# A change to a kernel

A Trainium2 kernel in raw Bass. Each change is traced through the code before it is run; then its result is given, and at the end why.

## The inputs

From the reference program:

~~~python
D_MODEL = 1024
BATCH = 1
SEQ = 512
DEPTH = 2
DEC_BATCH = 8
DEC_SEQ = 16
PAST_LEN = 512
CHUNK = 64
WINDOW = 128
N_WIN_CHUNKS = WINDOW // CHUNK
HEAD_DIM = 64
HEADS_A = 8
KV_HEADS_A = 2
GROUP = HEADS_A // KV_HEADS_A
SWA_SCALE = HEAD_DIM ** -0.5
HEADS_B = 8
Q_LORA = 384
KV_LORA = 128
NOPE_DIM = 64
ROPE_DIM = 32
V_DIM = 64
MLA_SCALE = (NOPE_DIM + ROPE_DIM) ** -0.5
ROPE_THETA = 10000.0
Q_BLOCK = 128
IN_SPLITS = (HEADS_A * HEAD_DIM, KV_HEADS_A * HEAD_DIM, KV_HEADS_A * HEAD_DIM, Q_LORA, KV_LORA, ROPE_DIM)
IN_W = sum(IN_SPLITS)
NUM_BUCKETS = 32
MAX_DIST = 128
D_FF = 2816
CONV_W = 3
ALPHA = (2 * DEPTH) ** 0.25
BETA = (8 * DEPTH) ** -0.25
LN_EPS = 1e-5
RMS_EPS = 1e-6
kernel_name = 'hybrid_swa_mla_convglu_stream_step'
f32 = jnp.float32
_drawn_inputs = setup_inputs
def setup_inputs(seed: int = 0) -> dict:
    key = jax.random.key(seed)
    ks = iter(jax.random.split(key, 32))
    def nrm(shape, scale):
        return jax.random.normal(next(ks), shape, f32) * scale
    L = DEPTH
    return {
        'x_prompt': nrm((BATCH, SEQ, D_MODEL), 1.0),
        'x_sample': nrm((DEC_BATCH, DEC_SEQ, D_MODEL), 1.0),
        'cache_swa_k': nrm((L, DEC_BATCH, WINDOW, KV_HEADS_A, HEAD_DIM), 1.0),
        'cache_swa_v': nrm((L, DEC_BATCH, WINDOW, KV_HEADS_A, HEAD_DIM), 1.0),
        'cache_mla_ckv': nrm((L, DEC_BATCH, PAST_LEN, KV_LORA), 1.0),
        'cache_mla_krope': nrm((L, DEC_BATCH, PAST_LEN, ROPE_DIM), 1.0),
        'state_conv': nrm((L, DEC_BATCH, CONV_W - 1, D_FF), 1.0),
        'rel_bias': nrm((NUM_BUCKETS, HEADS_A), 0.5),
        'w_in': nrm((L, D_MODEL, IN_W), D_MODEL ** -0.5),
        'attn_sinks': nrm((L, HEADS_A), 1.0),
        'q_norm': 1.0 + nrm((L, Q_LORA), 0.02),
        'w_uq': nrm((L, Q_LORA, HEADS_B, NOPE_DIM + ROPE_DIM), Q_LORA ** -0.5),
        'kv_norm': 1.0 + nrm((L, KV_LORA), 0.02),
        'w_uk': nrm((L, KV_LORA, HEADS_B, NOPE_DIM), KV_LORA ** -0.5),
        'w_uv': nrm((L, KV_LORA, HEADS_B, V_DIM), KV_LORA ** -0.5),
        'w_proj_a': nrm((L, HEADS_A * HEAD_DIM, D_MODEL), (HEADS_A * HEAD_DIM) ** -0.5),
        'w_proj_b': nrm((L, HEADS_B * V_DIM, D_MODEL), (HEADS_B * V_DIM) ** -0.5),
        'w_gate': nrm((L, D_MODEL, 2 * D_MODEL), D_MODEL ** -0.5),
        'b_gate': nrm((L, 2 * D_MODEL), 0.02),
        'w_out': nrm((L, D_MODEL, D_MODEL), D_MODEL ** -0.5 * BETA),
        'ln1_g': 1.0 + nrm((L, D_MODEL), 0.02),
        'ln1_b': nrm((L, D_MODEL), 0.02),
        'w_up': nrm((L, D_MODEL, 2 * D_FF), D_MODEL ** -0.5),
        'conv_w': nrm((L, CONV_W, D_FF), CONV_W ** -0.5),
        'conv_b': nrm((L, D_FF), 0.02),
        'w_down': nrm((L, D_FF, D_MODEL), D_FF ** -0.5 * BETA),
        'ln2_g': 1.0 + nrm((L, D_MODEL), 0.02),
        'ln2_b': nrm((L, D_MODEL), 0.02),
    }
def setup_inputs(seed=0):
    import zlib
    import numpy as np
    out = dict(_drawn_inputs(seed))
    spreads = {}
    factors = {'cache_mla_ckv': 2.826,
     'cache_mla_krope': 5.388,
     'rel_bias': 3.221,
     'attn_sinks': 8.0,
     'q_norm': 8.0,
     'kv_norm': 2.977,
     'b_gate': 8.0,
     'conv_b': 8.0}
    for name, (base, spread) in spreads.items():
        noise = np.random.default_rng([zlib.crc32(name.encode()), seed]).standard_normal(out[name].shape)
        drawn = base * np.exp(spread * noise) if base else spread * noise
        out[name] = __import__('jax').numpy.asarray(drawn.astype(out[name].dtype))
    for name, factor in factors.items():
        out[name] = (out[name] * factor).astype(out[name].dtype)
    return out
~~~

## The kernel

This version passes the check below. Parts that the changes do not touch are left out, as marked.

~~~python
from contextlib import ExitStack
import numpy as np
import concourse.bass as bass
from concourse import mybir
F32 = mybir.dt.float32
F32R = mybir.dt.float32r
ALU = mybir.AluOpType
ACT = mybir.ActivationFunctionType
AX = mybir.AxisListType.X
P = 128
DEPTH, D, SEQ, NREQ, TDEC, PAST, CHUNK, WINDOW = 2, 1024, 512, 8, 16, 512, 64, 128
TS = NREQ * TDEC
T = SEQ + TS
HT = T // 2
KD = D // P
HEADS, GROUPS, HD = 8, 2, 64
GH = HEADS // GROUPS
QL, KVL, ROPE, NOPE, VD = 384, 128, 32, 64, 64
KQ = QL // P
DFF, CW = 2816, 3
NF = DFF // P
# ... lines 22 to 27 left out
NEG = -(2.0 ** 100)
NB = SEQ // P
WB = WINDOW + P
# ... lines 31 to 34 left out
Z_W = [2048, 2048, 1024, 2048, 2048, 2048]
UQ_W = [1536, 1536]
SLAB_W = (Z_W + UQ_W + [2048] * KD + [2048] * 4 + [2048] * 4 + [2048] * F1 + [F1 * P] * KD + [2048] * F2 + [F2 * P] * KD)
NS = len(SLAB_W)
S_UQ = len(Z_W)
# ... lines 40 to 45 left out
S_DN2 = S_UP2 + F2
assert NS == S_DN2 + KD and NS % 2 == 0
H_GP = S_GATE
# ... lines 49 to 56 stand in the diff
J_DN1 = J_UP1 + 2 * F1
J_UP2 = J_DN1 + KD
J_DN2 = J_UP2 + 2 * F2
NJ = J_DN2 + KD + 3
JC = 3
# ... lines 62 to 68 stand in the diff
         + [(J_UP2 + 2 * k, J_UP2 + 2 * k + 1) for k in range(F2)] + [(before_norm(J_DN2, k),) * 2 for k in range(KD)])
def low_count(layer, which):
    return 3 + 3 * (2 * layer + which + 1) if layer >= 0 else 3
def half_slab(s, half):
    w = SLAB_W[s % NS]
    return slice(w // 2, w) if half else slice(0, w // 2)
# ... lines 75 to 99 left out
def build(nc, inp, out):
    ctx = ExitStack()
    with ctx:
        def sb(name, shape, dt=F32):
            return ctx.enter_context(nc.sbuf_tensor(name, shape, dt))
        x_hi = sb("x_hi", [P, KD, T], F32R)
        x_lo = sb("x_lo", [P, KD, T], F32R)
        w_raw = sb("w_raw", [P, 2, 2048])
        w_hi = sb("w_hi", [P, 2, 2048], F32R)
        w_lo = sb("w_lo", [P, 2, 2048], F32R)
        ident = sb("ident", [P, P])
        ones = sb("ones", [P, P])
        vec = sb("vec", [P, NV])
        hist = sb("hist", [P, NF, NREQ, CW - 1])
# ... lines 114 to 128 left out
        def place(name, at, shape, dt=F32):
            size = int(np.prod(shape[1:]))
            used[0] = max(used[0], at + size)
            with ExitStack() as s:
                if at:
                    s.enter_context(nc.sbuf_tensor("below_" + name, [P, at], F32))
                return s.enter_context(nc.sbuf_tensor(name, shape, dt))
        y_a = place("y_a", 0, [P, GH, T])
        cq_hi = place("cq_hi", 0, [P, KQ, T], F32R)
        v_t = place("v_t", 3 * T, [P, T])
# ... lines 139 to 141 left out
        q_lat = place("q_lat", o, [P, NREQ, P])
        w_uk = place("w_uk", o, [KVL, 4, P])
        q_nope = place("q_nope", o + 4 * P, [P, 4, TS])
        o += NREQ * P
        KB = NOPE + ROPE + NB
        kb = place("kb", o, [P, HEADS, SEQ])
        cq_sq = place("cq_sq", o, [P, KQ + 1, T])
        rms = place("rms", o + 4 * T, [P, 2, T])
# ... lines 150 to 155 stand in the diff
        cq_lo = place("cq_lo", o, [P, KQ, T], F32R)
        ckvc_t = place("ckvc_t", o, [P, PAST])
        krc_t = place("krc_t", o + PAST, [P, PAST])
# ... lines 159 to 162 left out
        v_tok = place("v_tok", o, [P, NB, P])
        ukc = place("ukc", o, [P, 4, KVL])
# ... lines 165 to 167 left out
        q_rs = packed[ROPE:2 * ROPE, :].rearrange("p (r h n) -> p r h n", r=NREQ, h=HEADS)
# ... lines 169 to 174 left out
        bias_p = place("bias_p", o, [P, HEADS, WB])
        tab_sb = place("tab_sb", o, [HEADS, REL])
        o += HEADS * WB
        probs = place("probs", o, [P, 2, 1024])
        probs_t = place("probs_t", o + 2048, [P, 2, 1024])
        logits = place("logits", o + 4096, [P, 2, HT])
# ... lines 181 to 187 stand in the diff
        third_z = [place("third_z%d" % k, o - NB * HEADS * VD + 1024 * k, [P, 1024], F32R) for k in range(2)]
        third_u = [place("third_u%d" % k, at, [P, 2048], F32R) for k, at in enumerate((o - NB * HEADS * VD, 28 * T))]
        first_hi = place("first_hi", 10 * T, [P, 2048], F32R)
        first_lo = [place("first_lo%d" % k, at, [P, 1024], F32R) for k, at in enumerate((10 * T + 2048, 40 * T))]
# ... lines 192 to 218 left out
        ctx.enter_context(nc.sbuf_tensor("arena", [P, used[0]], F32))
        ps = ctx.enter_context(nc.psum_tensor("ps", [P, 8, 512], F32))
        def sem(name):
            return ctx.enter_context(nc.semaphore(name))
        raw_loaded = [sem("raw_loaded0"), sem("raw_loaded1")]
        raw_free, whi_ready, wlo_ready = sem("raw_free"), sem("whi_ready"), sem("wlo_ready")
        low_made = sem("low_made")
        job_done, job_taken = sem("job_done"), sem("job_taken")
        table_loaded, consts_loaded = sem("table_loaded"), sem("consts_loaded")
        x_loaded = [sem("x_loaded%d" % k) for k in range(4)]
        first_raw = [sem("first_raw%d" % k) for k in range(2)]
        table_done, table_stored, bias_loaded = sem("table_done"), sem("table_stored"), sem("bias_loaded")
        bias_tab, bias_masked = sem("bias_tab"), sem("bias_masked")
        par_loaded = sem("par_loaded")
        sinks_ready = sem("sinks_ready")
        sq_added = sem("sq_added")
# ... lines 235 to 244 stand in the diff
        turned, turned_act, turned_dve, out_done, out_taken = (
            sem("turned"), sem("turned_act"), sem("turned_dve"), sem("out_done"), sem("out_taken"))
        yb_hi_ready, ya_hi_ready, ya_lo_ready = sem("yb_hi_ready"), sem("ya_hi_ready"), sem("ya_lo_ready")
        yb_lo_ready = sem("yb_lo_ready")
        gates_ready, mixed, h_hi_ready, h_lo_ready = sem("gates_ready"), sem("mixed"), sem("h_hi_ready"), sem("h_lo_ready")
        gate_done, gate_taken = sem("gate_done"), sem("gate_taken")
        gate_stored = [sem("gate_stored%d" % k) for k in range(2)]
        gate_loaded = [sem("gate_loaded%d" % k) for k in range(3)]
# ... lines 253 to 262 left out
        ext_ready, conv_ready, gelu_ready, fh_ready, fh_hi_ready, fh_lo_ready = (
            sem("ext_ready"), sem("conv_ready"), sem("gelu_ready"), sem("fh_ready"), sem("fh_hi_ready"),
            sem("fh_lo_ready"))
        ext_clear = sem("ext_clear")
        stored, kv_stored, layer_done = sem("stored"), sem("kv_stored"), sem("layer_done")
        settled = sem("settled")
        y_ready, y_stored = sem("y_ready"), sem("y_stored")
# ... lines 270 to 278 stand in the diff
            return slice(a * HT, (a + 1) * HT)
        def halves(ap):
            return ap.rearrange("p (a n) -> p a n", a=2)
        def pair(n, parts=slice(0, P)):
            k = 2 * (n % 4)
            return ps[parts, k:k + 2, 0:HT]
# ... lines 285 to 288 left out
        def settle(eng):
            eng.sem_inc(settled, 1)
        def turned_copy(u, half):
            kind, i, g = UNITS[u]
            b, bank = u % 2, 4 + half
            if kind == "Ap":
                nk = 1 if i == 0 else 2
                to = probs_t[:, b, :].rearrange("p (k g t q) -> p g t k q", k=2, g=GROUPS, t=2)[:, half, :, 0:nk, :]
                return to, ps[:, bank, :].rearrange("p (t k q) -> p t k q", t=2, k=2)[:, :, 0:nk, :]
            if kind == "As":
                rows = slice(0, TDEC) if half else slice(0, P)
                return probs_t[rows, b, half * P:half * P + P], ps[rows, bank, 0:P]
            if kind == "Bp":
                nk = i + 1
                to = probs_t[:, b, :].rearrange("p (k h q) -> p k h q", k=4, h=2)[:, 0:nk, half, :]
                return to, ps[:, bank, 0:nk * P].rearrange("p (k q) -> p k q", q=P)
# ... lines 305 to 310 stand in the diff
            return t[:, bass.ds(j, 1), :].rearrange("p a n -> p (a n)")
        def row4(t, j):
            if isinstance(j, int):
                return t[:, j]
            return t[:, bass.ds(j, 1)].rearrange("p a r n -> p (a r) n")
        block = ctx.enter_context(nc.Block())
        @block.sync
        def _(sp):
# ... lines 319 to 336 left out
            for layer in range(DEPTH):
# ... lines 338 to 345 left out
                def load_gate(j):
                    sp.wait_ge(raw_free, layer * NS + S_GATE + j + 1)
                    settle(sp)
                    sp.dma_start(w_raw[:, j % 2, :].rearrange("p (a n) -> p a n", a=2),
                                 inp["slabs"][bass.ds(layer * NS_HOST + H_GP + 2 * j, 2), :, 0:KD * P]
                                 .rearrange("a p n -> p a n")).then_inc(raw_loaded[j % 2], 16)
# ... lines 352 to 373 left out
                at = lambda name: inp[name][bass.ds(layer, 1)]
# ... lines 375 to 377 left out
                for a in range(2):
                    sp.wait_ge(xn_lo[a], layer * (2 * KD) + KD)
# ... lines 380 to 386 stand in the diff
                                 ).then_inc(par_loaded, 16)
                if layer == 0:
                    sp.dma_start(bass.AP(mask_dram.tensor, 0, [[P, 2 * NB * NB], [1, P]]),
                                 inp["mask_q"][1:1 + 2 * NB * NB, :]).then_inc(mask_made, 16)
                    sp.wait_ge(bias_tab, 1)
                    sp.dma_start(bass.AP(table_dram.tensor, 0, [[REL, HEADS], [PITCH + 1, P], [1, REL]]),
                                 tab_sb[:].unsqueeze(1).broadcast_to([HEADS, P, REL])).then_inc(table_stored, 16)
                    sp.wait_ge(mask_made, 16)
                    sp.dma_start(bass.AP(mask_dram.tensor, 0, [[SEQ + P, NB], [1, CHUNK]]),
                                 inp["mask_q"][0:1, 0:CHUNK].broadcast_to([NB, CHUNK])).then_inc(mask_made, 16)
                    sp.dma_start(bass.AP(mask_dram.tensor, NB * SEQ + CHUNK, [[SEQ + P, NB], [1, CHUNK]]),
                                 inp["ones"][0:NB, 0:CHUNK]).then_inc(mask_made, 16)
# ... lines 399 to 405 stand in the diff
                    settle(sp)
                    sp.wait_ge(table_stored, 16)
                    settle(sp)
                    for h in range(HEADS):
                        sp.dma_start(bias_s[h * TDEC:(h + 1) * TDEC, :],
                                     bass.AP(table_dram.tensor, h * REL + P - 1, [[PITCH, TDEC], [1, SKEYS]])
                                     ).then_inc(bias_loaded, 16)
# ... lines 413 to 430 left out
                sp.wait_ge(job_taken, layer * NJ + J_VA + 2)
                settle(sp)
                sp.dma_start(out["k"][bass.ds(layer, 1)].rearrange("a p n -> p (a n)"), k_t[:, SEQ - WINDOW:]
                             ).then_inc(kv_stored, 16)
                sp.dma_start(out["v"][bass.ds(layer, 1)].rearrange("a p n -> p (a n)"), v_t[:, SEQ - WINDOW:]
                             ).then_inc(kv_stored, 16)
# ... lines 437 to 455 stand in the diff
                    if r >= 1:
                        sp.wait_ge(out_done, layer * NU + (AS_LAST if r == 1 else BS_UNIT[r - 2]) + 1)
                        settle(sp)
                    row = lambda name: inp[name][bass.ds(layer * NREQ + r, 1)].rearrange("a p n -> p (a n)")
                    sp.dma_start(ckvc[:, r % 2, :], row("ckvc")).then_inc(bs_loaded, 16)
                    sp.dma_start(ckvc_t[:], row("ckvc_t")).then_inc(bs_loaded, 16)
                    sp.dma_start(krc_t[ROPE:2 * ROPE, :], row("krc_t")).then_inc(bs_loaded, 16)
                for c in range(4 * NG):
# ... lines 464 to 469 stand in the diff
                        sp.dma_start(out["kc_keep"][bass.ds(layer, 1)].rearrange("a p r n -> p (a r) n"),
                                     at("kc_t").rearrange("a p r n -> p (a r) n")[:, :, TDEC:]).then_inc(stored, 16)
                        sp.dma_start(out["vc_keep"][bass.ds(layer, 1)].rearrange("a p r n -> p (a r) n"),
                                     at("vc").rearrange("a p r n -> p (a r) n")[TDEC:]).then_inc(stored, 16)
# ... lines 474 to 511 left out
        def _(pool):
# ... lines 513 to 518 left out
            def low(s, slab, layer=0, made=0, other=1, slot=None, at=None):
                slot = s % 2 if slot is None else slot
                for half in range(2):
                    c = half_slab(s, half)
                    if half == other and made:
                        if half == 1:
                            pool.wait_ge(wlo_ready, layer * (2 * NS) + slab * 2 + 1)
                        pool.wait_ge(low_made, made)
                        pool.sem_inc(wlo_ready, 1)
                        continue
                    pool.wait_ge(whi_ready, layer * (2 * NS) + slab * 2 + (half + 1))
                    hi, to = (w_hi[:, slot, c], w_lo[:, slot, c]) if at is None else (at[0][:, c], at[1][half][:])
                    pool.tensor_tensor(to, w_raw[:, s % 2, c], hi.bitcast(F32), ALU.subtract).then_inc(wlo_ready, 1)
                pool.wait_ge(wlo_ready, layer * (2 * NS) + slab * 2 + 2)
                pool.sem_inc(raw_free, 1)
            low(0, 0, made=1, other=0)
            low(1, 1)
            taken_over(2, 0, low_count(-1, 0))
            for layer in range(DEPTH):
                def low_loop(s0, n):
# ... lines 539 to 546 stand in the diff
                low_loop(S_UP1 + 4, F1 // 2 - 2)
                low_loop(S_DN1, KD // 2)
                low_loop(S_UP2, F2 // 2)
# ... lines 550 to 555 left out
        def _(act):
# ... lines 557 to 569 left out
            def root_table():
                A(root_of_one[:], ones[:, 0:1], ACT.Sqrt)
# ... lines 572 to 580 left out
            for layer in range(DEPTH):
                def high(s, i=0, per=0, jper=0, halves_=(0, 1)):
                    slab = s + i * per
                    for half in halves_:
                        act.wait_ge(raw_loaded[s % 2], layer * (NS * 8) + 8 * (slab - s % 2) + 16)
                        if S_GATE <= s - 2 < S_PROJ:
                            act.wait_ge(gate_done, layer * NG + 4 * (s - 2 - S_GATE) + 2 * half + 2)
                        else:
# ... lines 589 to 608 stand in the diff
                high(6)
                for k in range(4):
                    job(J_KN + k)
                    A(kb[0:NOPE, 2 * k, :], ps[0:NOPE, 2 * ((J_KN + k) % 4), :], ACT.Copy).then_inc(kn_even, 1)
# ... lines 613 to 631 stand in the diff
                    act.wait_ge(peak_ready, layer * NU + u + 1)
                    if u >= 2:
                        act.wait_ge(turned, layer * NU + u - 1)
                    if kind == "Ap":
                        n = P if i == 0 else WB
# ... lines 637 to 727 left out
                def norm(which, job0, v_beta, ahead0, ahead1, third=None):
# ... lines 729 to 750 left out
                    if third is not None:
                        to, s = third
# ... lines 753 to 829 left out
        def _(dve):
# ... lines 831 to 838 left out
            TT, TSC, STT = dve.tensor_tensor, dve.tensor_scalar, dve.scalar_tensor_tensor
# ... lines 840 to 862 left out
            for layer in range(DEPTH):
                restart()
                def job(n):
                    dve.wait_ge(job_done, layer * NJ + JC + n + 1)
                def take(n, to, src=None):
                    job(n)
                    dve.tensor_copy(to, pair(n) if src is None else src).then_inc(job_taken, 1)
                for k in range(KQ):
                    take(J_CQ + k, halves(cqz[:, k, :]))
                take(J_CKV, halves(ckv_t[:]))
                for k in range(KQ - 1):
                    dve.wait_ge(sq_ready, layer * (KQ + 1) + KQ)
# ... lines 875 to 884 stand in the diff
                TSC(nsink_p[:], sink_p[:], -1.0, None, ALU.mult).then_inc(sinks_ready, 1)
                TSC(nsink_s[:], sink_s[:], -1.0, None, ALU.mult).then_inc(sinks_ready, 1)
                def take_queries(n, to, streams):
                    job(n)
                    src = pair(n)
                    dve.tensor_copy(to[:, 0:HT], src[:, 0, :])
                    dve.tensor_copy(to[:, HT:SEQ], src[:, 1, 0:SEQ - HT])
                    src = src[:, 1, SEQ - HT:]
# ... lines 893 to 922 left out
                for k in range(NB):
                    dve.wait_ge(v_b_ready, layer * NB + k + 1)
                    dve.sem_inc(job_taken, 1)
                take(J_VN, v_new.rearrange("p a n -> p (a n)"), flat(2 * (J_VN % 4), 1024, slice(0, TDEC)))
                take(J_CN, ckv_new.rearrange("p a n -> p (a n)"), flat(2 * (J_CN % 4), 1024, slice(0, TDEC)))
                for k in range(4):
                    job(J_NOPE + k)
                    src = pair(J_NOPE + k)
                    for hh in range(2):
                        hp = slice(hh * NOPE, (hh + 1) * NOPE)
# ... lines 933 to 958 stand in the diff
                    dve.wait_ge(scores_done, layer * NU + u + 1)
                    if kind == "Ap":
                        n = P if i == 0 else WB
                        heads = lambda x: x.rearrange("p (g t) -> p g t", g=GROUPS)[:, :, 2 * g:2 * g + 2]
                        two = lambda x: x.rearrange("p (g t) -> p g t", g=GROUPS)
# ... lines 964 to 1001 left out
                def take_out(u):
# ... lines 1003 to 1005 left out
                    if kind == "Ap":
                        to, src = y_a[:, 2 * g:2 * g + 2, i * P:(i + 1) * P], o[:, 0:2 * P].rearrange("p (t q) -> p t q", t=2)
                    elif kind == "As":
                        s0 = SEQ + i * TDEC
                        dve.tensor_copy(y_a[0:HD, :, s0:s0 + TDEC], o[0:HD, 0:HD].rearrange("p (t q) -> p t q", t=GH))
                        to, src = y_a[HD:P, :, s0:s0 + TDEC], o[HD:P, HD:P].rearrange("p (t q) -> p t q", t=GH)
                    elif kind == "Bp":
                        to, src = y_b[:, g, i * P:(i + 1) * P], o[:, 0:P]
                    else:
                        to, src = q_lat[:, i, :], o[:, 0:P]
                    dve.tensor_copy(to, src).then_inc(out_taken, 1)
# ... lines 1017 to 1024 stand in the diff
                    if u + 2 < NU:
                        peaks(u + 2)
                    if u >= NAP:
                        turned_half(u)
# ... lines 1029 to 1035 stand in the diff
                take_out(NU - 1)
                for k in range(4):
                    dve.wait_ge(ya_hi_ready, layer * 4 + k + 1)
                    TT(ya_lo[:, k, :], y_a[:, k, :], ya_hi[:, k, :].bitcast(F32), ALU.subtract).then_inc(ya_lo_ready, 1)
                take(J_UV, y_b[:, :, SEQ:], ps[:, 2 * (J_UV % 4), :].rearrange("p (k n) -> p k n", k=4))
                for k in range(4):
                    dve.wait_ge(yb_hi_ready, layer * 4 + k + 1)
                    TT(yb_lo[:, k, :], y_b[:, k, :], yb_hi[:, k, :].bitcast(F32), ALU.subtract).then_inc(yb_lo_ready, 1)
# ... lines 1044 to 1114 left out
                def norm(which, job0, v_gain, v_beta, second, third):
# ... lines 1116 to 1142 left out
                    def low(a, k):
                        dve.wait_ge(xn_hi[a], base * KD + (KD + k + 1))
                        STT(x_lo[:, k, cols(a)], res[:, k, cols(a)], vec[:, v_beta + k:v_beta + k + 1],
                            x_hi[:, k, cols(a)].bitcast(F32), ALU.add, ALU.subtract).then_inc(xn_lo[a], 1)
# ... lines 1147 to 1266 left out
        def _(pe):
            MM = pe.matmul
# ... lines 1269 to 1272 left out
            for layer in range(DEPTH):
                def start_job(n, i=0, per=0):
                    if n >= 4:
                        pe.wait_ge(job_taken, layer * NJ + (n - 3 + 1) + i * per)
                    else:
                        pe.wait_ge(job_taken, layer * NJ + 1)
# ... lines 1279 to 1283 left out
                def dense(n, s, tile0, tiles, hi, lo, part=None, i=0, jper=0, sper=0, ready=None, at=None):
                    start_job(n, i, jper)
                    if part is not None:
                        weights(s, part % 2, i, sper)
                    out_ = pair(n)
                    for t in range(tiles):
                        if part == 2 and t == tiles // 2:
                            weights(s, 1, i, sper)
                        if ready is not None:
                            ready(t)
                        c = (tile0 + t) * P
                        wh, wl = (w_hi[:, s % 2, c:c + P], w_lo[:, s % 2, c:c + P]) if at is None else (
                            at[0][:, c:c + P], at[1][:, c:c + P])
                        for x, w in ((hi, wh), (lo, wh), (hi, wl)):
                            for a in range(2):
                                ins = MM(out_[:, a, :], w, x[:, t, a * HT:(a + 1) * HT],
                                         start=t == 0 and w is wh and x is hi, stop=t == tiles - 1 and w is wl)
                    ins.then_inc(job_done, 1)
# ... lines 1302 to 1319 left out
                def four(n, s, before, first=False, at=None):
                    at = [(w_hi[:, k, :], [w_lo[:, k, 0:1024], w_lo[:, k, 1024:2048]]) for k in range(2)] if at is None else at
                    def part(j, t, low):
                        hi, lows = at[j // 2]
# ... lines 1324 to 1365 left out
                for n, k in ((J_SCQ, KQ - 1), (J_SCKV, KQ)):
                    start_job(n)
                    pe.wait_ge(consts_loaded, 32)
                    pe.wait_ge(sq_ready, layer * (KQ + 1) + KQ + 1)
                    if n == J_SCQ:
                        pe.wait_ge(sq_added, layer * (KQ - 1) + KQ - 1)
                    full(n, ones[:], cq_sq[:, k, :]).then_inc(job_done, 1)
# ... lines 1373 to 1379 stand in the diff
                z(J_KA, 5, 0, 0)
                z(J_VA, 5, KD, 1)
                pe.wait_ge(ckv_ready, layer + 1)
                pe.wait_ge(job_taken, layer * NJ + J_WUK + 2)
                for k in range(4):
                    start_job(J_KN + k)
                    MM(ps[:, 2 * ((J_KN + k) % 4), :], w_uk[:, k, :], ckv_t[:, 0:SEQ], start=True, stop=True
                       ).then_inc(job_done, 1)
                for b in range(NB):
                    start_job(J_V + b)
                    MM(ps[:, 2 * ((J_V + b) % 4), :], ckv_t[:, b * P:(b + 1) * P], uv[:], start=True, stop=True
                       ).then_inc(job_done, 1)
                for n, src in ((J_VN, v_t), (J_CN, ckv_t)):
                    start_job(n)
                    for r in range(NREQ):
                        c = SEQ + r * TDEC
                        ins = pe.transpose(ps[0:TDEC, 2 * (n % 4) + r // 4, (r % 4) * P:(r % 4 + 1) * P],
                                           src[:, c:c + TDEC], ident[:])
                    ins.then_inc(job_done, 1)
# ... lines 1399 to 1420 stand in the diff
                    bank = 2 * b
                    if u >= 2:
# ... lines 1423 to 1432 stand in the diff
                        for t in range(2):
                            for gg in range(GROUPS):
                                gp = slice(gg * HD, (gg + 1) * HD)
                                ins = MM(ps[:, bank + gg, t * WB:t * WB + n], q_a[gp, 2 * g + t, i * P:(i + 1) * P],
                                         k_t[gp, k0:k0 + n], start=True, stop=True)
                    elif kind == "As":
                        if i == 0:
                            pe.wait_ge(par_loaded, layer * (16 * N_PAR) + 16 * N_PAR)
# ... lines 1441 to 1492 left out
                def values(u):
# ... lines 1494 to 1511 left out
                    elif kind == "Bp":
                        for k in range(i + 1):
                            for hh in range(2):
                                h, hp = 2 * g + hh, slice(hh * VD, (hh + 1) * VD)
# ... lines 1516 to 1524 left out
                def gate_half(h):
# ... lines 1526 to 1532 left out
                    for t in range(4 * q, 4 * q + 4):
                        c0 = (which * KD + t) * P
                        wh, wl = w_hi[:, j % 2, c0:c0 + P], w_lo[:, j % 2, c0:c0 + P]
                        for x, w in ((x_hi, wh), (x_lo, wh), (x_hi, wl)):
                            ins = MM(ps[:, 7, 0:HT], w, x[:, t, a * HT:(a + 1) * HT],
# ... lines 1538 to 1548 stand in the diff
                for u in range(NU):
                    if u + 2 < NU:
                        scores(u + 2)
# ... lines 1552 to 1561 left out
                for h in range(HEADS):
                    hp = slice(h % 2 * VD, (h % 2 + 1) * VD)
# ... lines 1564 to 1630 left out
                for k in range(2):
                    s, n = S_UP1 + 2 + k, J_UP1 + 4 + 2 * k
                    at = third_u if k == 0 else None
# ... lines 1634 to 1682 left out
def constants():
    f = np.float32
    pos = np.concatenate([np.arange(SEQ), np.tile(PAST + np.arange(TDEC), NREQ)]).astype(f)
    half = ROPE // 2
    inv = (f(10000.0) ** (-np.arange(half, dtype=f) / f(half))).astype(f)
    ang = pos[None, :] * inv[:, None]
    cos, sin = np.cos(ang).astype(f), np.sin(ang).astype(f)
# ... lines 1690 to 1709 left out
def kernel(x_prompt, x_sample, cache_swa_k, cache_swa_v, cache_mla_ckv, cache_mla_krope, state_conv,
# ... lines 1711 to 1742 left out
    inp = {k[3:]: nc.dram_tensor(k, v.shape, mybir.dt.from_np(v.dtype), kind="ExternalInput").ap()
# ... lines 1744 to 1761 left out
~~~

## The check

Each version is built for the chip and then run in the instruction-level simulator with its race detector on. The run must end, and the outputs must be finite and agree with the reference within bounds. A version can fail by a data race, a semaphore race, a deadlock, NaN or inf, wrong values, a read of memory that it has not written, or a refusal by the build. The simulator fills memory that was never written with NaN and refuses most reads of bytes that still belong to an earlier tile. The race detector takes semaphore waits and drains, with what follows from them, as order. Queue order serves between TensorE's matmuls and transposes, except in the row-tile case below; on another engine it does not order a compute instruction's write after an earlier compute instruction's read, whatever the distance. It also counts as data races, when nothing orders them, two engines on one PSUM bank and 32-partition quadrant, reads included; two matmuls from different row tiles of one tiling mode into one bank and quadrant; and two Pool instructions in which different Q7 cores both read or both write the same 16 partitions, the cores being counted from each operand's start partition. A wait on an engine's compute instruction covers its earlier compute instructions. Most reads of SBUF or PSUM bytes last written under another tensor's name are refused, padding included.

## Change 1, to the kernel above

~~~diff
--- before.py
+++ after.py
@@ -49,8 +49,8 @@
 NS_HOST = NS + 4
 J_CQ, J_CKV, J_KR, J_QA0, J_SCQ, J_SCKV, J_QA2, J_KA, J_VA = 0, 3, 4, 5, 7, 8, 9, 12, 13
 J_WUK, J_KN, J_V, J_VN, J_CN, J_NOPE, J_LAT, J_TOK = 11, 14, 18, 22, 23, 24, 30, 31
-J_ROPE = (28, 29, 32, 33)
-J_UV = 34
+J_ROPE = (28, 29)
+J_UV = 32
 J_PROJ = J_UV + 1
 J_OUT = J_PROJ + 2 * KD
 J_UP1 = J_OUT + KD + 3
@@ -62,7 +62,7 @@
 def before_norm(job0, k):
     return job0 + k + (k >= 2)
 J_SHIFT, J_SUM, J_SQUARES = 2, KD + 1, KD + 2
-USERS = ([(0, 1), (2, 3), (4, 4), (5, 6), (9, 10), (J_KA, J_VA), (J_NOPE + 3,) * 2, (J_ROPE[3],) * 2]
+USERS = ([(0, 1), (2, 3), (4, 4), (5, 6), (9, 10), (J_KA, J_VA), (J_NOPE + 3,) * 2, J_ROPE]
          + [None] * KD + [(J_PROJ + 4 * k + 1, J_PROJ + 4 * k + 3) for k in range(4)]
          + [(before_norm(J_OUT, 2 * k), before_norm(J_OUT, 2 * k + 1)) for k in range(4)]
          + [(J_UP1 + 2 * k, J_UP1 + 2 * k + 1) for k in range(F1)] + [(J_DN1 + k,) * 2 for k in range(KD)]
@@ -150,6 +150,7 @@
         o += HEADS * SEQ
         qb = place("qb", o, [P, HEADS, SEQ])
         kr_t = place("kr_t", o, [32, 2, T])
+        sin_k = place("sin_k", o, [P, T])[ROPE:2 * ROPE, :]
         o += HEADS * SEQ
         kc_t = place("kc_t", o, [P, NREQ, WINDOW])
         vc = place("vc", o + NREQ * WINDOW, [P, NREQ, P])
@@ -181,7 +182,7 @@
         cqz = place("cqz", o, [P, KQ, T])
         cos_t = place("cos_t", o + 3 * T, [P, T])
         sin_t = place("sin_t", o + 4 * T, [P, T])
-        q_r = [place("q_r0", o + 2 * T, [P, T]), place("q_r1", 0, [P, T])]
+        q_r = [place("q_r%d" % k, k * T, [P, T]) for k in range(2)]
         o += 4096 + T
         v_b = place("v_b", o, [P, NB, HEADS * VD])
         o += NB * HEADS * VD
@@ -235,10 +236,10 @@
         sq_ready, rms_std, cq_scaled, cq_hi_ready, cq_lo_ready = (
             sem("sq_ready"), sem("rms_std"), sem("cq_scaled"), sem("cq_hi_ready"), sem("cq_lo_ready"))
         ckv_ready, kr_ready = sem("ckv_ready"), sem("kr_ready")
-        qr_ready, qrs_ready, exp_table = sem("qr_ready"), sem("qrs_ready"), sem("exp_table")
+        qr_ready, exp_table = sem("qr_ready"), sem("exp_table")
         bs_loaded = sem("bs_loaded")
         mask_made, rows_loaded = sem("mask_made"), sem("rows_loaded")
-        rotated_loaded = [sem("rotated_loaded0"), sem("rotated_loaded1")]
+        rotated_stored, rotated_loaded = sem("rotated_stored"), sem("rotated_loaded")
         kn_even, kn_odd, v_b_ready = sem("kn_even"), sem("kn_odd"), sem("v_b_ready")
         scores_done, peak_ready, exp_ready, probs_ready = (
             sem("scores_done"), sem("peak_ready"), sem("exp_ready"), sem("probs_ready"))
@@ -270,9 +271,11 @@
         dve_chain = sem("dve_chain")
         N_STORE = 5
         KF = KD - 2
-        N_PAR = 11
+        N_PAR = 12
         N_ROWS = 3
         gate_dram = nc.dram_tensor("gate_logits", (2 * KD, P, T), F32).ap()
+        rot_dram = nc.dram_tensor("rotated", (2, P, SEQ), F32).ap()
+        rot_s_dram = nc.dram_tensor("rotated_streams", (2, NREQ, P, TDEC), F32).ap()
         mask_dram = nc.dram_tensor("mask_rows", (2, NB, SEQ), F32).ap()
         table_dram = nc.dram_tensor("bias_table", (P * (PITCH + 1),), F32).ap()
         def cols(a):
@@ -305,6 +308,12 @@
             if half:
                 return probs_t[64:64 + TDEC, b, PAST:PAST + P], ps[0:TDEC, bank, 0:P]
             return probs_t[:, b, 0:PAST], ps[:, bank, 0:PAST]
+        def rotary_parts(x, half):
+            return [x[:, 768 * k:768 * k + QL].rearrange("p (t h n) -> p t h n", t=KQ, h=4)[:, :, :, 16 * half:16 * half + 16]
+                    for k in range(2)]
+        def rotary_places(x, half):
+            to = x[:, half * QL:(half + 1) * QL].rearrange("p (t k h n) -> p t k h n", t=KQ, k=2, h=4)
+            return [to[:, :, k] for k in range(2)]
         def row(t, j):
             if isinstance(j, int):
                 return t[:, j, :]
@@ -380,7 +389,9 @@
                     settle(sp)
                 sp.dma_start(vec[:], at("vec").rearrange("a p n -> p (a n)")).then_inc(par_loaded, 16)
                 sp.dma_start(cos_t[:], inp["cos"]).then_inc(par_loaded, 16)
-                sp.dma_start(sin_t[:], inp["sin"]).then_inc(par_loaded, 16)
+                sp.dma_start(sin_t[:], bass.AP(inp["sin"].tensor, ROPE // 2 * T, [[0, HEADS], [T, ROPE // 2], [1, T]])
+                             ).then_inc(par_loaded, 16)
+                sp.dma_start(sin_k, inp["sin"][ROPE:2 * ROPE, :]).then_inc(par_loaded, 16)
                 for k in range(2):
                     rows_ = slice(k * NOPE, (k + 1) * NOPE)
                     sp.dma_start(ukc[rows_, :, :], at("ukp").rearrange("a p (j two) n -> p (a j) two n", two=2)[rows_, :, k, :]
@@ -399,7 +410,6 @@
                 sp.dma_start(uv[:], at("uv").rearrange("a p n -> p (a n)")).then_inc(par_loaded, 16)
                 sp.dma_start(sink_p[:], at("sinks").rearrange("a p n -> p (a n)")).then_inc(par_loaded, 16)
                 sp.dma_start(sink_s[:], at("sinks_s").rearrange("a p n -> p (a n)")).then_inc(par_loaded, 16)
-                sp.dma_start(hist[:], at("hist").rearrange("a p f r c -> p (a f) r c")).then_inc(par_loaded, 16)
                 load_slab(4)
                 if layer == 0:
                     sp.wait_ge(mask_made, 48)
@@ -437,19 +447,28 @@
                 sp.dma_start(out["ckv"][bass.ds(layer, 1)].rearrange("a p n -> p (a n)"), ckv_t[:]).then_inc(stored, 16)
                 sp.dma_start(out["kr"][bass.ds(layer, 1)].rearrange("a p n -> p (a n)"), kr_r
                              ).then_inc(stored, 16)
+                sp.wait_ge(job_taken, layer * NJ + J_ROPE[1] + 2)
+                settle(sp)
+                sp.dma_start(kc_t[:], at("kc_t").rearrange("a p r n -> p (a r) n")).then_inc(par_loaded, 16)
+                sp.dma_start(vc[:], at("vc").rearrange("a p r n -> p (a r) n")).then_inc(par_loaded, 16)
+                sp.dma_start(hist[:], at("hist").rearrange("a p f r c -> p (a f) r c")).then_inc(par_loaded, 16)
+                load_gate(2)
                 for k in range(2):
                     sp.wait_ge(qr_ready, layer * 2 + k + 1)
                     settle(sp)
-                    for q in range(4):
-                        sp.dma_start(qb[NOPE:NOPE + ROPE, 4 * k + q, :], q_r[k][32 * q:32 * q + 32, 0:SEQ]
-                                     ).then_inc(rotated_loaded[k], 16)
-                    if k == 0:
-                        load_gate(2)
-                sp.wait_ge(job_taken, layer * NJ + J_ROPE[3] + 2)
-                settle(sp)
-                sp.dma_start(kc_t[:], at("kc_t").rearrange("a p r n -> p (a r) n")).then_inc(par_loaded, 16)
-                sp.dma_start(vc[:], at("vc").rearrange("a p r n -> p (a r) n")).then_inc(par_loaded, 16)
+                    sp.dma_start(rot_dram[k], q_r[k][:, 0:SEQ]).then_inc(rotated_stored, 16)
+                    sp.dma_start(rot_s_dram[k].rearrange("r p n -> p r n"),
+                                 q_r[k][:, SEQ:].rearrange("p (r n) -> p r n", r=NREQ)).then_inc(rotated_stored, 16)
                 load_gate(3)
+                def load_rotated():
+                    sp.wait_ge(rotated_stored, (layer + 1) * 64)
+                    settle(sp)
+                    for k in range(2):
+                        by_head = rot_dram[k].rearrange("(h x) n -> x h n", x=ROPE // 2)
+                        rows_ = slice(16 * k, 16 * k + 16)
+                        sp.dma_start(qb[NOPE:NOPE + ROPE, :, :][rows_], by_head).then_inc(rotated_loaded, 16)
+                        sp.dma_start(q_rs[rows_].rearrange("p r h n -> p (r h) n"),
+                                     rot_s_dram[k].rearrange("r (h x) n -> x (r h) n", x=ROPE // 2)).then_inc(rotated_loaded, 16)
                 def load_cache(r):
                     sp.wait_ge(scores_done, layer * NU + (AS_LAST if r == 0 else BS_UNIT[r - 1]) + 1)
                     settle(sp)
@@ -464,6 +483,8 @@
                     for r in range(NREQ):
                         if c == quarter_at_scores(AS_LAST if r == 0 else BS_UNIT[r - 1]):
                             load_cache(r)
+                    if c == 8:
+                        load_rotated()
                     if c % 4 == 3:
                         store_gate(c // 4)
                     if c == 4 * NG // 2:
@@ -539,8 +560,20 @@
                     with pool.Fori(0, n) as i:
                         for k in range(2):
                             low(s0 + k, s0 + k + i * 2, layer)
+                def low_rotary(s):
+                    for half in range(2):
+                        pool.wait_ge(whi_ready, layer * (2 * NS) + s * 2 + (half + 1))
+                        for to, src, hi in zip(rotary_places(w_lo[:, s % 2, :], half), rotary_parts(w_raw[:, s % 2, :], half),
+                                               rotary_places(w_hi[:, s % 2, :], half)):
+                            ins = pool.tensor_tensor(to, src, hi.bitcast(F32), ALU.subtract)
+                        ins.then_inc(wlo_ready, 1)
+                    pool.wait_ge(wlo_ready, layer * (2 * NS) + s * 2 + 2)
+                    pool.sem_inc(raw_free, 1)
                 for s in range(3, S_UP1 + 1):
-                    low(s, s, layer)
+                    if s == S_UQ + 1:
+                        low_rotary(s)
+                    else:
+                        low(s, s, layer)
                 low(S_UP1 + 1, S_UP1 + 1, layer, low_count(layer, 0) - 2)
                 taken_over(S_UP1 + 2, layer, low_count(layer, 0))
                 low(S_UP1 + 3, S_UP1 + 3, layer)
@@ -589,20 +622,30 @@
                             act.wait_ge(job_done, layer * NJ + (JC + USERS[s - 2][half] + 1) + i * jper)
                         c = half_slab(s, half)
                         A(w_hi[:, s % 2, c], w_raw[:, s % 2, c], ACT.Copy).then_inc(whi_ready, 1)
+                def high_rotary(s):
+                    act.wait_ge(raw_loaded[s % 2], layer * (NS * 8) + 8 * (s - s % 2) + 16)
+                    for half in range(2):
+                        act.wait_ge(job_done, layer * NJ + (JC + USERS[s - 2][half] + 1))
+                        for to, src in zip(rotary_places(w_hi[:, s % 2, :], half), rotary_parts(w_raw[:, s % 2, :], half)):
+                            ins = A(to, src, ACT.Copy)
+                        ins.then_inc(whi_ready, 1)
                 def job(n):
                     act.wait_ge(job_done, layer * NJ + JC + n + 1)
                 def taken(n):
                     act.wait_ge(job_taken, layer * NJ + n + 2)
+                if layer == 0:
+                    act.wait_ge(consts_loaded, 32)
+                    root_table()
                 for k in range(KQ + 1):
                     taken(J_CQ + k)
                     src = cqz[:, k, :] if k < KQ else ckv_t[:]
                     A(cq_sq[:, k, :], src, ACT.Square).then_inc(sq_ready, 1)
                 high(3)
                 high(4)
-                high(5)
                 for k, (n, width) in enumerate(((J_SCQ, QL), (J_SCKV, KVL))):
                     job(n)
                     A(halves(rms[:, k, :]), pair(n), ACT.Sqrt, bias=RMS_EPS, scale=1.0 / width).then_inc(rms_std, 1)
+                high(5)
                 for k in range(KQ):
                     act.wait_ge(cq_scaled, layer * KQ + k + 1)
                     A(cq_hi[:, k, :], cqz[:, k, :], ACT.Copy).then_inc(cq_hi_ready, 1)
@@ -613,19 +656,11 @@
                 for k in range(NB):
                     job(J_V + k)
                     A(v_b[:, k, :], ps[:, 2 * ((J_V + k) % 4), :], ACT.Copy).then_inc(v_b_ready, 1)
-                high(7)
+                high_rotary(7)
                 high(8)
-                def stream_queries(k):
-                    act.wait_ge(qr_ready, layer * 2 + k + 1)
-                    for q in range(4):
-                        ins = A(q_rs[:, :, 4 * k + q, :],
-                                q_r[k][32 * q:32 * q + 32, SEQ:].rearrange("p (r n) -> p r n", r=NREQ), ACT.Copy)
-                    ins.then_inc(qrs_ready, 1)
-                stream_queries(0)
                 act.wait_ge(sinks_ready, layer * 2 + 2)
                 A(st_es[:, 0, :], nsink_p[:, 0:GH], ACT.Exp).then_inc(exp_table, 1)
                 high(9)
-                stream_queries(1)
                 def exps(u):
                     kind, i, g = UNITS[u]
                     b = u % 2
@@ -875,10 +910,10 @@
                     if k:
                         dve.wait_ge(sq_added, layer * (KQ - 1) + k)
                     TT(cq_sq[:, KQ - 1, :], cq_sq[:, KQ - 1, :], cq_sq[:, k, :], ALU.add).then_inc(sq_added, 1)
-                dve.wait_ge(par_loaded, layer * (16 * N_PAR) + 16 * (N_PAR - 2))
+                dve.wait_ge(par_loaded, layer * (16 * N_PAR) + 16 * (N_PAR - 3))
                 job(J_KR)
                 link(TT(halves(kr_t[:, 0, :]), pair(J_KR, slice(0, 32)), halves(cos_t[0:32, :]), ALU.mult))
-                TT(halves(kr_t[:, 1, :]), pair(J_KR, slice(32, 64)), halves(sin_t[32:64, :]), ALU.mult
+                TT(halves(kr_t[:, 1, :]), pair(J_KR, slice(32, 64)), halves(sin_k), ALU.mult
                    ).then_inc(job_taken, 1)
                 dve.wait_ge(job_taken, layer * NJ + J_KR + 2)
                 TT(kr_r, kr_t[:, 0, :], kr_t[:, 1, :], ALU.add).then_inc(kr_ready, 1)
@@ -933,26 +968,26 @@
                         dve.tensor_copy(qb[0:NOPE, 2 * k + hh, 0:HT], src[hp, 0, :])
                         dve.tensor_copy(qb[0:NOPE, 2 * k + hh, HT:SEQ], src[hp, 1, 0:SEQ - HT])
                     dve.tensor_copy(q_nope[:, k, :], src[:, 1, SEQ - HT:]).then_inc(job_taken, 1)
-                for k in range(2):
-                    n0, n1 = J_ROPE[2 * k:2 * k + 2]
-                    job(n0)
-                    TT(halves(cqz[:, 0, :]), pair(n0), halves(cos_t[:]), ALU.mult).then_inc(job_taken, 1)
-                    job(n1)
-                    TT(halves(cqz[:, 1, :]), pair(n1), halves(sin_t[:]), ALU.mult).then_inc(job_taken, 1)
-                    dve.wait_ge(job_taken, layer * NJ + n1 + 2)
-                    TT(q_r[k][:], cqz[:, 0, :], cqz[:, 1, :], ALU.add).then_inc(qr_ready, 1)
-                    dve.wait_ge(qr_ready, layer * 2 + k + 1)
-                    if k == 0:
-                        job(J_LAT)
-                        for hh in range(2):
-                            ins = dve.tensor_copy(
-                                q_lat[:].rearrange("p r (k two n) -> p k two r n", two=2, n=TDEC)[:, :, hh],
-                                ps[:, 2 * (J_LAT % 4) + hh, :].rearrange("p (k r n) -> p k r n", k=4, r=NREQ))
-                        ins.then_inc(job_taken, 1)
-                        take(J_TOK, v_tok[:].rearrange("p a n -> p (a n)"), ps[:, 2 * (J_TOK % 4), :])
-                        dve.wait_ge(bias_loaded, 16 * HEADS + (layer + 1) * 32)
-                        dve.memset(bias_p[0:CHUNK, :, WB - CHUNK:], NEG).then_inc(bias_masked, 1)
-                        dve.memset(bias_p[CHUNK:, :, 0:CHUNK], NEG).then_inc(bias_masked, 1)
+                n0, n1 = J_ROPE
+                job(n0)
+                TT(halves(cqz[:, 0, :]), pair(n0), halves(cos_t[:]), ALU.mult)
+                TT(halves(cqz[:, 1, :]), pair(n0), halves(sin_t[:]), ALU.mult).then_inc(job_taken, 1)
+                job(n1)
+                TT(halves(cqz[:, 2, :]), pair(n1), halves(sin_t[:]), ALU.mult)
+                TT(halves(q_r[1][:]), pair(n1), halves(cos_t[:]), ALU.mult).then_inc(job_taken, 1)
+                dve.wait_ge(job_taken, layer * NJ + n1 + 2)
+                TT(q_r[0][:], cqz[:, 0, :], cqz[:, 2, :], ALU.subtract).then_inc(qr_ready, 1)
+                TT(q_r[1][:], q_r[1][:], cqz[:, 1, :], ALU.add).then_inc(qr_ready, 1)
+                job(J_LAT)
+                for hh in range(2):
+                    ins = dve.tensor_copy(
+                        q_lat[:].rearrange("p r (k two n) -> p k two r n", two=2, n=TDEC)[:, :, hh],
+                        ps[:, 2 * (J_LAT % 4) + hh, :].rearrange("p (k r n) -> p k r n", k=4, r=NREQ))
+                ins.then_inc(job_taken, 1)
+                take(J_TOK, v_tok[:].rearrange("p a n -> p (a n)"), ps[:, 2 * (J_TOK % 4), :])
+                dve.wait_ge(bias_loaded, 16 * HEADS + (layer + 1) * 32)
+                dve.memset(bias_p[0:CHUNK, :, WB - CHUNK:], NEG).then_inc(bias_masked, 1)
+                dve.memset(bias_p[CHUNK:, :, 0:CHUNK], NEG).then_inc(bias_masked, 1)
                 def peaks(u):
                     kind, i, g = UNITS[u]
                     b = u % 2
@@ -1017,8 +1052,6 @@
                 dve.wait_ge(sinks_ready, layer * 2 + 2)
                 dve.wait_ge(bias_masked, layer * 2 + 2)
                 peaks(0)
-                dve.wait_ge(rotated_loaded[0], (layer + 1) * 64)
-                dve.wait_ge(qrs_ready, layer * 2 + 2)
                 peaks(1)
                 normalise(0)
                 for u in range(NU):
@@ -1029,7 +1062,7 @@
                     if u + 1 < NU:
                         normalise(u + 1)
                     if u == 1:
-                        dve.wait_ge(rotated_loaded[1], (layer + 1) * 64)
+                        dve.wait_ge(rotated_stored, (layer + 1) * 64)
                         dve.wait_ge(kv_stored, (layer + 1) * 32)
                     if u >= 1:
                         take_out(u - 1)
@@ -1373,7 +1406,7 @@
                 z(9, 4, 0, 0)
                 z(10, 4, KD, 1)
                 start_job(J_WUK)
-                pe.wait_ge(par_loaded, layer * (16 * N_PAR) + 16 * (N_PAR - 2))
+                pe.wait_ge(par_loaded, layer * (16 * N_PAR) + 16 * (N_PAR - 3))
                 for k in range(4):
                     ins = pe.transpose(ps[:, 2 * (J_WUK % 4), k * P:(k + 1) * P], ukc[:, k, :], ident[:])
                 ins.then_inc(job_done, 1)
@@ -1399,22 +1432,21 @@
                 pe.wait_ge(cq_lo_ready, layer * KQ + KQ)
                 for k in range(4):
                     dense(J_NOPE + k, S_UQ, KQ * k, KQ, cq_hi, cq_lo, {0: 0, 2: 1}.get(k))
-                for k in range(4):
-                    dense(J_ROPE[k], S_UQ + 1, KQ * k, KQ, cq_hi, cq_lo, {0: 0, 2: 1}.get(k))
-                    if k == 1:
-                        start_job(J_LAT)
-                        pe.wait_ge(job_taken, layer * NJ + J_NOPE + 3 + 2)
-                        for t in range(4):
-                            for hh in range(2):
-                                hp = slice(hh * NOPE, (hh + 1) * NOPE)
-                                ins = MM(ps[:, 2 * (J_LAT % 4) + hh, t * TS:(t + 1) * TS], ukc[hp, t, :],
-                                         q_nope[hp, t, :], start=True, stop=True)
-                        ins.then_inc(job_done, 1)
-                        start_job(J_TOK)
-                        for b in range(NB):
-                            ins = pe.transpose(ps[:, 2 * (J_TOK % 4), b * P:(b + 1) * P], v_t[:, b * P:(b + 1) * P],
-                                               ident[:])
-                        ins.then_inc(job_done, 1)
+                for k in range(2):
+                    dense(J_ROPE[k], S_UQ + 1, KQ * k, KQ, cq_hi, cq_lo, k)
+                start_job(J_LAT)
+                pe.wait_ge(job_taken, layer * NJ + J_NOPE + 3 + 2)
+                for t in range(4):
+                    for hh in range(2):
+                        hp = slice(hh * NOPE, (hh + 1) * NOPE)
+                        ins = MM(ps[:, 2 * (J_LAT % 4) + hh, t * TS:(t + 1) * TS], ukc[hp, t, :],
+                                 q_nope[hp, t, :], start=True, stop=True)
+                ins.then_inc(job_done, 1)
+                start_job(J_TOK)
+                for b in range(NB):
+                    ins = pe.transpose(ps[:, 2 * (J_TOK % 4), b * P:(b + 1) * P], v_t[:, b * P:(b + 1) * P],
+                                       ident[:])
+                ins.then_inc(job_done, 1)
                 def scores(u):
                     kind, i, g = UNITS[u]
                     b = u % 2
@@ -1423,10 +1455,8 @@
                         pe.wait_ge(exp_ready, layer * NU + u - 1)
                     if u == B_FIRST:
                         pe.wait_ge(kr_ready, layer + 1)
-                        pe.wait_ge(qrs_ready, layer * 2 + 2)
                         pe.wait_ge(rows_loaded, layer * (16 * N_ROWS) + 16 * N_ROWS)
-                        for k in range(2):
-                            pe.wait_ge(rotated_loaded[k], (layer + 1) * 64)
+                        pe.wait_ge(rotated_loaded, (layer + 1) * 64)
                     if kind == "Ap":
                         n = P if i == 0 else WB
                         k0 = (i + 1) * P - n
@@ -1538,11 +1568,11 @@
                                      start=t == 0 and w is wh and x is x_hi, stop=t == KD - 1 and w is wl)
                     if q == 1:
                         ins.then_inc(gate_done, 1)
-                pe.wait_ge(job_taken, layer * NJ + J_ROPE[2] + 2)
+                pe.wait_ge(job_taken, layer * NJ + J_ROPE[0] + 2)
                 scores(0)
                 gate_half(0)
                 gate_half(1)
-                pe.wait_ge(job_taken, layer * NJ + J_ROPE[3] + 2)
+                pe.wait_ge(job_taken, layer * NJ + J_ROPE[1] + 2)
                 scores(1)
                 gate_half(2)
                 gate_half(3)
~~~

### Trace

1. Hunks in order.
- J_ROPE becomes (28, 29), J_UV 32, so NJ falls by 2.
- `USERS[7]` becomes `J_ROPE`, that is (28, 29), in place of (33, 33).
- `sin_k` is placed at `kr_t`'s offset, partitions 32 to 63; `q_r` moves to arena 0 and T.
- Semaphores: `qrs_ready` is gone, `rotated_stored` is new, `rotated_loaded` is single. N_PAR is 12. Two DRAM buffers are added.
- `rotary_parts` and `rotary_places` are added.
- SP: `sin_t` comes from a repeated source, `sin_k` is loaded, `hist` is moved, and the rotated queries go out to DRAM and back.
- Pool `low_rotary` and ACT `high_rotary` handle slab 7. ACT's `root_table` is called in layer 0, `high(5)` moves, `stream_queries` goes.
- DVE: one rotary block on two jobs. PE: two rotary jobs, then J_LAT and J_TOK; waits are renamed.

2. Job counts. Jobs 28, 29, 30, 31 and 32 use PSUM pairs 0, 1, 2, 3 and 0. DVE increments `job_taken` in that order: twice in the rotary block, once for J_LAT, once for J_TOK. NJ derives from J_UV, so the layer base follows. `scores(0)` uses banks 0 and 1 and waits for `J_ROPE[0] + 2`, job 28 taken; `scores(1)` uses banks 2 and 3 and waits for job 29. Both match.

3. Banks 4 to 7. J_LAT holds banks 4 and 5, J_TOK bank 6. The transposes of unit 0 need probabilities from `normalise(0)`, which stands after both takes on DVE. `gate_half(0)` writes bank 7, last used by job 27, which DVE takes before job 28. No overlap there.

4. par_loaded. Early loads: `vec`, `cos_t`, `sin_t`, `sin_k`, two `ukc`, `uv`, `sink_p`, `sink_s`, so 9, equal to N_PAR - 3. The late three (`kc_t`, `vc`, `hist`) follow `sp.wait_ge(job_taken, layer * NJ + J_ROPE[1] + 2)`, which itself comes after the waits for 144. Can they fill that count early? No, by that line. `scores` of the first As unit waits for all 192.

5. sin_k. It lies on `qb`'s bytes, partitions 32 to 63, while `kr_t` has partitions 0 to 31. The DMA writes it under its own name; DVE reads it in J_KR. DVE writes `qb[0:NOPE]` only in the J_NOPE block, later on DVE and behind several job waits. In layer 1 the load comes after `xn_lo` of the preceding norm, past all attention of layer 0.

6. Arithmetic of the rotation. The old jobs 0 and 2 of slab 7 were the ones multiplied by cos, at columns 0 and 768, which is what `rotary_parts` takes. `rotary_places` for half 0 fills columns 0 to 383, and for half 1 columns 384 to 767, each tile being 8 heads by 16. `q_r[0]` is x1 cos - x2 sin and `q_r[1]` is x2 cos + x1 sin. The table rows of `constants` are partly left out; rows 16 to 31 of `sin` as positive sine fits either sign convention. The source of `sin_t` has three dims of [8, 16, T] against [128, T]; the element counts agree, and the printed lines show no rule on the dim count.

7. DVE hazards. `q_r` covers `cq_hi` tiles 0 and 1; its first write follows `job(n1)`, so PE has finished reading `cq_hi`. The two adds follow `wait_ge(job_taken, ... n1 + 2)`, which covers the four products. `y_a` shares the bytes of `q_r`; `take_out(0)` comes after `rotated_stored` reaches 64, all four stores of the layer.

8. The return trip. `load_rotated` waits for all 64 of `rotated_stored` before it reads DRAM. PE waits for `rotated_loaded` at 64 per layer, four DMAs, before the first B unit. The exact place of `c == 8` against that unit depends on a left-out function.

9. Slab 7 in the weight slots. Slot 1. `high_rotary(7)` writes half 0 after J_KA is done and half 1 after J_VA; slab 5 held these in columns 0 to 1023 and 1024 to 2047, and the new writes stay in 0 to 767. Half 1 is columns 384 to 767, which belong to J_KA, also done by then. Safe.

10. Who overwrites slab 7? Slab 9, a gate slab of width 2048, in the same slot. `high(9)` runs `for half in halves_`. The test `S_GATE <= s - 2 < S_PROJ` with s - 2 = 7 is false: six Z slabs and two UQ slabs put S_GATE at 8. So it waits for `USERS[7][half]`. For half 0 that is job 28 done. `half_slab(9, 0)` is columns 0 to 1023, and `A(w_hi[:, 1, 0:1024], ...)` writes them.

11. What does job 29 read? `dense(J_ROPE[1], S_UQ + 1, KQ * 1, KQ, ...)` takes c = (3 + t) * 128: columns 384, 512 and 640 of `w_hi[:, 1]` and `w_lo[:, 1]`. All lie inside 0 to 1023. Thus half 0 of slab 9 overwrites job 29's weights after a wait that covers only job 28. Formerly both halves waited for the last rotary job.

12. Does another wait order it? Before `high(9)` ACT waits for job 27 through `high(8)`, and for `sinks_ready`, which DVE raises before the queries are taken. The removed `stream_queries(0)` held a `qr_ready` wait; it is gone and nothing replaces it. The remaining wait is `raw_loaded[1]` for slab 9. That DMA's issue is in left-out lines, but `load_gate(2)` is printed directly after the `J_ROPE[1]` wait with no `load_gate(1)` between them, so slab 9's load comes before that wait on SP. It needs slab 7's `raw_free`, which `low_rotary` gives before job 29.

13. Pool follows: `low(9)` half 0 waits only for `whi_ready` and writes `w_lo[:, 1, 0:1024]`, which job 29 also reads. The same gap occurs in both layers. TensorE queue order does not bind ACT or Pool; the Trainium skill's overview says the engines run in parallel and meet only through semaphores.

14. Weighing. The missing order between job 29's reads and ACT's write of slab 9 half 0 holds on every schedule, whatever the timing, and is met in layer 0 before the attention units. If the write lands early, the rotary queries would also be wrong, but the race comes first. The `sin_t` source shape is a smaller doubt about the build. The forecast is a data race on `w_hi` slot 1, columns 384 to 767, with `w_lo` alike.

Verdict before the run: it fails with a data race (chance of passing: 6 in 100).

### Result

The version failed with a data race.

~~~text
RaceCondition: Single-core race (core 0)
WRITE(w_hi) without proper synchronization with prior op READ(w_hi) which is PE instruction #655, but this WRITE is only synchronized with PE instructions through #651.
Prior Instruction I-8205 :  PE Matmult out=[dt.float32@ps_set+1536:[[4096, 128], [1, 320]]] in=[dt.float32r@cq_lo_set+320:[[1920, 128], [1, 320]], dt.float32r@w_hi_set+2432:[[4096, 128], [1, 128]]] start_tensor_calc=False stop_tensor_calc=False tile_size=(128, 128) tile_position=(0, 0) 
Current Instruction I-1725 : ACT Activation wait:S[job_done]>=32 out=[dt.float32r@w_hi_set+2048:[[4096, 128], [1, 1024]]] in=[dt.float32@w_raw_set+2048:[[4096, 128], [1, 1024]], 0, 1, 0] func=ActivationFunctionType.Copy  update:S[whi_ready]++1
~~~

## Trying a fix

Steps 10 and 11 found it: the ACT write waits for `job_done` 32, that is 3 + 28 + 1, so PE is covered through #651. #655 is job 29's read at column 384 (2432 - 2048). The first half in `USERS[7]` needs job 29, which also orders Pool's `w_lo` write.

~~~diff
--- before.py
+++ after.py
@@ -63,5 +63,5 @@
     return job0 + k + (k >= 2)
 J_SHIFT, J_SUM, J_SQUARES = 2, KD + 1, KD + 2
-USERS = ([(0, 1), (2, 3), (4, 4), (5, 6), (9, 10), (J_KA, J_VA), (J_NOPE + 3,) * 2, J_ROPE]
+USERS = ([(0, 1), (2, 3), (4, 4), (5, 6), (9, 10), (J_KA, J_VA), (J_NOPE + 3,) * 2, (J_ROPE[1],) * 2]
          + [None] * KD + [(J_PROJ + 4 * k + 1, J_PROJ + 4 * k + 3) for k in range(4)]
          + [(before_norm(J_OUT, 2 * k), before_norm(J_OUT, 2 * k + 1)) for k in range(4)]
~~~

Slab 9's first half now waits for count 33, after job 29's last read, and Pool follows through `whi_ready`. Job 29 needs nothing that ACT does after `high(8)` and the slab 7 halves, and the second half already had this wait, so no new cycle arises. A second fault could still show: the place of `c == 8` or the PSUM pairs shifted by two jobs, whose users are partly left out. Chance of passing: 81 in 100.

The patched version passed the check.

The pass confirms that job 29 is the last reader that half 0 of slab 9 must wait for, and shows no second fault; the patched version was not run on a chip. It cures the fault and keeps the compact rotary slab. It gives up only the overlap of that half's conversion with job 29, which was the fault itself. The `c == 8` and PSUM doubts, which rested partly on left-out lines, did not come true.

## Why change 1 failed

The deciding rule comes from the code and the check: a write into a weight slot needs a wait that covers the last reader of every column it overwrites. Before the change `(J_ROPE[3],) * 2` gave both halves that wait, on job 33. The Trainium skill's overview says that engines synchronise only through semaphores, so a chip could read overwritten weights too; that was not run.

The trace in hindsight. Steps 10 and 11 decided it, and they hold.

Step 12 is false in a detail: `load_gate(2)` is not "printed directly after the `J_ROPE[1]` wait"; a `settle` and three `dma_start` lines (`kc_t`, `vc`, `hist`) stand between. The conclusion does not depend on it. Step 7's "two adds" are a subtract (`q_r[0]`) and an add (`q_r[1]`); the order it gives for them is right.

Step 12's place for slab 9's load, step 8's place of `c == 8` and step 10's S_GATE rested on left-out lines or inference.

The pass of the patched version settles the `sin_t` source shape, the sine sign and the `c == 8` place for this check. Step 13's `w_lo` gap was real by the code, though not named by the message; the patched version closes it through `whi_ready`.

To carry over. When a weight slab is repacked into fewer columns, recheck which job last reads each half of the slot: a per-half release is valid only if every reader of that half is done, not the job of the same index.
